# A change to a kernel

A Trainium2 kernel in Tile. Each change is traced through the code before it is run; then its result is given, and at the end why.

## The inputs

From the reference program:

~~~python
D_MODEL = 2048
BATCH = 1
SEQ = 256
DEPTH = 1
SSD_WIDTH = D_MODEL
SSD_HEADDIM = 64
SSD_HEADS = SSD_WIDTH // SSD_HEADDIM
SSD_GROUPS = 4
SSD_STATE = 128
SSD_CONV_K = 3
SSD_CHUNK = 128
SC_WIDTH = D_MODEL
SC_GROUPS = 32
SC_CONV_K = 3
MIX_WIDTH = SSD_WIDTH + SC_WIDTH
XBC_WIDTH = SSD_WIDTH + 2 * SSD_GROUPS * SSD_STATE
IN_COLS = SSD_WIDTH + XBC_WIDTH + 2 * SSD_HEADS + 3 * SC_WIDTH
PEER_HEADS = 8
N_KEYS = 128
N_EXPERTS = N_KEYS * N_KEYS
PEER_TOPK = 16
D_QUERY = 512
PEER_TOKEN_BLOCK = 128
DEEPNORM_ALPHA = (2.0 * DEPTH) ** 0.25
DEEPNORM_BETA = (8.0 * DEPTH) ** -0.25
NORM_EPS = 1e-5
DT_MIN = 0.001
DT_MAX = 0.1
A_MIN = 1.0
A_MAX = 16.0
kernel_name = 'hymba_bissd_shortconv_peer_deepnorm_adaln'
_drawn_inputs = setup_inputs
def setup_inputs(seed: int = 0) -> dict:
    key = jax.random.key(seed)
    ks = jax.random.split(key, 24)
    f32 = jnp.float32
    L = DEPTH
    def nrm(k, shape, std):
        return jax.random.normal(k, shape, f32) * std
    def dt_bias(k):
        dt = jnp.exp(jax.random.uniform(k, (L, SSD_HEADS), f32, math.log(DT_MIN), math.log(DT_MAX)))
        return dt + jnp.log(-jnp.expm1(-dt))
    return {
        'x': nrm(ks[0], (BATCH, SEQ, D_MODEL), 1.0),
        'c': nrm(ks[1], (BATCH, D_MODEL), 1.0),
        'w_ada': nrm(ks[2], (L, D_MODEL, 6 * D_MODEL), D_MODEL ** -0.5),
        'b_ada': nrm(ks[3], (L, 6 * D_MODEL), 0.01),
        'w_in': nrm(ks[4], (L, D_MODEL, IN_COLS), D_MODEL ** -0.5),
        'conv_ssd_w': nrm(ks[5], (L, SSD_CONV_K, XBC_WIDTH), SSD_CONV_K ** -0.5),
        'conv_ssd_b': nrm(ks[6], (L, XBC_WIDTH), 0.01),
        'dt_bias_f': dt_bias(ks[7]),
        'dt_bias_b': dt_bias(ks[8]),
        'a_log_f': jnp.log(jax.random.uniform(ks[9], (L, SSD_HEADS), f32, A_MIN, A_MAX)),
        'a_log_b': jnp.log(jax.random.uniform(ks[10], (L, SSD_HEADS), f32, A_MIN, A_MAX)),
        'd_skip': 1.0 + nrm(ks[11], (L, SSD_HEADS), 0.02),
        'ssd_norm_g': 1.0 + nrm(ks[12], (L, SSD_WIDTH), 0.02),
        'short_conv_w': nrm(ks[13], (L, SC_CONV_K, SC_WIDTH), SC_CONV_K ** -0.5),
        'sc_norm_g': 1.0 + nrm(ks[14], (L, SC_WIDTH), 0.02),
        'w_out': nrm(ks[15], (L, MIX_WIDTH, D_MODEL), DEEPNORM_BETA * MIX_WIDTH ** -0.5),
        'ln1_g': 1.0 + nrm(ks[16], (L, D_MODEL), 0.02),
        'ln1_b': nrm(ks[17], (L, D_MODEL), 0.01),
        'w_query': nrm(ks[18], (L, D_MODEL, PEER_HEADS * D_QUERY), D_MODEL ** -0.5),
        'sub_keys': nrm(ks[19], (L, PEER_HEADS, 2, N_KEYS, D_QUERY // 2), (D_QUERY // 2) ** -0.5),
        'expert_u': nrm(ks[20], (L, N_EXPERTS, D_MODEL), D_MODEL ** -0.5),
        'expert_v': nrm(ks[21], (L, N_EXPERTS, D_MODEL), DEEPNORM_BETA),
        'ln2_g': 1.0 + nrm(ks[22], (L, D_MODEL), 0.02),
        'ln2_b': nrm(ks[23], (L, D_MODEL), 0.01),
    }
def setup_inputs(seed=0):
    import zlib
    import numpy as np
    out = dict(_drawn_inputs(seed))
    spreads = {}
    factors = {'conv_ssd_b': 6.164,
     'd_skip': 19.173,
     'ssd_norm_g': 3.68,
     'sc_norm_g': 3.991,
     'ln2_g': 7.794,
     'ln2_b': 16.216,
     'ln1_b': 2.725}
    for name, (base, spread) in spreads.items():
        noise = np.random.default_rng([zlib.crc32(name.encode()), seed]).standard_normal(out[name].shape)
        drawn = base * np.exp(spread * noise) if base else spread * noise
        out[name] = jnp.asarray(drawn.astype(out[name].dtype))
    for name, factor in factors.items():
        out[name] = (out[name] * factor).astype(out[name].dtype)
    return out
~~~

## The kernel

This version passes the check below. Lines that stand in the diff are not repeated here, as marked.

~~~python
from contextlib import ExitStack
import concourse.bass as bass
import concourse.tile as tile
from concourse import mybir
from concourse._compat import with_exitstack
F32 = mybir.dt.float32
F32R = mybir.dt.float32r
BF16 = mybir.dt.bfloat16
U32 = mybir.dt.uint32
I32 = mybir.dt.int32
AF = mybir.ActivationFunctionType
ALU = mybir.AluOpType
AX = mybir.AxisListType
PSUM = bass.MemoryType.PSUM
DRAM = bass.MemoryType.DRAM
P = 128
S = 256
D = 2048
ND = D // P
NE = 128
ALPHA = 2.0 ** 0.25
# ... lines 22 to 27 stand in the diff
    nc = tc.nc
    V, A, G, T = nc.vector, nc.scalar, nc.gpsimd, nc.tensor
    def dump(name, ap):
        if dbg and name in dbg:
            nc.sync.dma_start(dbg[name], ap)
    def pool(stack, name, bufs=1, **kw):
        return stack.enter_context(tc.tile_pool(name=name, bufs=bufs, reuse_waits="tile", **kw))
    const = pool(ctx, "const")
    stream = pool(ctx, "stream", 3)
    dram = ctx.enter_context(tc.tile_pool(name="dram", bufs=1, space=DRAM))
    acs_d = dram.tile([64, S], F32, name="acs_d")
    ax_d = dram.tile([ND, P, S], F32, name="ax_d")
    gel_d = dram.tile([STAGE, P, S], F32, name="gel_d")
    ident = const.tile([P, P], F32, name="ident")
    iota = const.tile([P, P], F32, name="iota")
    G.iota(iota, pattern=[[1, P]], base=0, channel_multiplier=0, allow_small_or_imprecise_dtypes=True)
    ones = const.tile([P, P], F32, name="ones")
    V.memset(ones, 1.0)
    eps_t = const.tile([P, 1], F32, name="eps_t")
    V.memset(eps_t, EPS)
    sc = const.tile([P, ND], F32, name="sc")
    badaT = const.tile([P, 6, ND], F32, name="badaT")
# ... lines 50 to 57 stand in the diff
            A.activation(hi, raw, AF.Copy)
            lo = pool.tile([P, 1024], F32R, name="lo", tag="lo")[:, :width]
# ... lines 60 to 68 stand in the diff
        T.matmul(ps, wh, ml, start=False, stop=False)
        T.matmul(ps, wl, mh, start=False, stop=stop)
    def proj(pss, srcs, mh, ml, nk, pool=stream):
        for g in range(nk // 8):
            for ps, src in zip(pss, srcs):
                wh, wl = wsplit(src[:, g * 1024:(g + 1) * 1024], pool)
                for i in range(8):
                    k = g * 8 + i
                    mm3(ps, wh[:, i], wl[:, i], mh[:, k], ml[:, k], k == 0, k == nk - 1)
    def split(hi, lo, x):
        A.activation(hi, x, AF.Copy)
        V.tensor_tensor(lo, x, hi.bitcast(F32), op=ALU.subtract)
    def rsqrt(r, v, t):
# ... lines 82 to 91 stand in the diff
            else:
                V.scalar_tensor_tensor(acc[:, cs], w, sc[:, j:j + 1], acc[:, cs], op0=ALU.mult, op1=ALU.add)
    def ada_cols(pm, part, acc, m0=0):
        n = acc.shape[1] // P
        ps = pm.tile([P, 512], F32, name="ps_ac", tag="pm")[:, :n]
        for m in range(n):
            T.matmul(ps[:, m:m + 1], acc[:, m * P:(m + 1) * P], ones[:, 0:1], start=True, stop=True)
        V.scalar_tensor_tensor(mod[:, part, m0:m0 + n], ps, 1.0 if part in (1, 4) else 0.0,
                               badaT[:, part, m0:m0 + n], op0=ALU.add, op1=ALU.add)
    class Norm:
        def __init__(self, pool, pm, rT):
            self.pool, self.pm, self.rT = pool, pm, rT
            self.s, self.aS, self.aQ = (pool.tile([P, S], F32, name=n) for n in ("ln_s", "ln_a", "ln_q"))
        def total(self, x):
            ps = self.pm.tile([P, 512], F32, name="ps_ln", tag="pm")[:, :S]
            T.matmul(ps, ones, x, start=True, stop=True)
            return ps
        def add(self, d):
            r = self.rT[:, d]
            if d == 0:
                A.activation(self.s, self.total(r), AF.Copy, scale=1.0 / P)
            V.tensor_tensor(r, r, self.s, op=ALU.subtract)
            if d == 0:
                V.tensor_copy(self.aS, r)
                A.activation(self.aQ, r, AF.Square)
            else:
                sq = self.pool.tile([P, S], F32, name="ln_sq", tag="ln_sq", bufs=2)
                A.activation(sq, r, AF.Square)
                V.tensor_tensor(self.aS, self.aS, r, op=ALU.add)
                V.tensor_tensor(self.aQ, self.aQ, sq, op=ALU.add)
        def finish(self):
            dl, v, t, rs = (self.pool.tile([P, S], F32, name=n) for n in ("ln_d", "ln_v", "ln_t", "ln_r"))
            A.activation(dl, self.total(self.aS), AF.Copy, scale=1.0 / D)
            A.activation(v, self.total(self.aQ), AF.Identity, scale=1.0 / D, bias=eps_t)
            A.activation(t, dl, AF.Square)
            V.tensor_tensor(v, v, t, op=ALU.subtract)
            A.activation(rs, v, AF.Ln)
            A.activation(rs, rs, AF.Exp, scale=-0.5)
            rsqrt(rs, v, t)
            return dl, rs
    st2 = ExitStack()
    stR = ExitStack()
# ... lines 134 to 160 stand in the diff
    jp = prm.tile([P, P], I32, name="jp")
    G.iota(jp, pattern=[[1, P]], base=0, channel_multiplier=-1)
    V.tensor_scalar(ident, jp, 0.0, None, op0=ALU.is_equal)
    msk = prm.tile([P, 4, P], F32, name="msk")
    for k, op in enumerate((ALU.is_ge, ALU.is_le, ALU.is_lt, ALU.is_gt)):
        V.tensor_scalar(msk[:, k], jp, 0.0, None, op0=op)
    triF, triB, strF, strB = (msk[:, k] for k in range(4))
    bones = prm.tile([P, P], F32, name="bones")
    V.memset(bones, 0.0)
    V.memset(bones[:64, :64], 1.0)
    V.memset(bones[64:, 64:], 1.0)
    V.tensor_scalar(cw, cw, 0.5, None, op0=ALU.mult)
    V.tensor_scalar(cb, cb, 0.5, None, op0=ALU.mult)
    H = 64
    acT = prm.tile([P, 2, H], F32, name="acT")
    lnT = prm.tile([P, 2, H], F32, name="lnT")
    offT = prm.tile([P, H], F32, name="offT")
    st0 = ExitStack()
# ... lines 179 to 214 stand in the diff
    from collections import deque
    later = deque()
    def ada_rest():
        for part in (2, 3, 4):
            acc = ada.tile([P, D], F32, name="adacc", tag="adacc", bufs=1)
            for j in range(ND):
                ada_step(ada, part, j, acc)
                if j < ND - 1:
                    yield
            ada_cols(ada_ps[0], part, acc)
            yield
    ada_ps = [pm]
    rest = ada_rest()
    state = {"j": 0, "a": 0}
    def background(n):
        for _ in range(n):
            while later:
                try:
                    next(later[0])
                    break
                except StopIteration:
                    later.popleft()
    def inproj():
        j = state["j"]
        state["j"] += 1
        if j < 14:
            return first[j // 2][:, j % 2]
# ... lines 242 to 248 stand in the diff
        return ps
    def conv(src, w, b, dst):
        A.activation(dst, src, AF.Identity, scale=w[:, 1:2], bias=0.0 if b is None else b)
        V.scalar_tensor_tensor(dst[:, 1:], src[:, :S - 1], w[:, 0:1], dst[:, 1:], op0=ALU.mult, op1=ALU.add)
        V.scalar_tensor_tensor(dst[:, :S - 1], src[:, 1:], w[:, 2:3], dst[:, :S - 1], op0=ALU.mult, op1=ALU.add)
    def conv_silu(src, k, dst):
        u = tmp("t0")
        conv(src, cw[:, k], cb[:, k:k + 1], u)
        th = tmp("t1")
        A.activation(th, u, AF.Tanh)
        V.scalar_tensor_tensor(dst, th, 1.0, u, op0=ALU.add, op1=ALU.mult)
    def rms(ss, n, ys, gs, chunk):
        v, r, t = tmp("t2"), tmp("t3"), tmp("t4")
        A.activation(v, ss, AF.Identity, scale=1.0 / n, bias=eps_t)
        A.activation(r, v, AF.Ln)
        A.activation(r, r, AF.Exp, scale=-0.5)
        rsqrt(r, v, t)
        for i, (y, g) in enumerate(zip(ys, gs)):
            V.scalar_tensor_tensor(y, y, g, r, op0=ALU.mult, op1=ALU.mult)
            split(yh[:, chunk + i], yl[:, chunk + i], y)
    ps = inproj()
    dt, xr, u, q = (tmp(t)[:H] for t in ("t1", "t2", "t3", "t4"))
    V.tensor_scalar(xr, ps[:H], dtb, None, op0=ALU.add)
    A.activation(u, xr, AF.Abs)
    A.activation(u, u, AF.Exp, scale=-1.0)
    V.tensor_scalar(q, u, 2.0, None, op0=ALU.add)
    V.reciprocal(q, q)
    V.tensor_tensor(u, u, q, op=ALU.mult)
    V.tensor_tensor(q, u, u, op=ALU.mult)
    V.tensor_scalar(dt, q, 1.0 / 15, 1.0 / 13, op0=ALU.mult, op1=ALU.add)
    for k in (11, 9, 7, 5, 3, 1):
        V.tensor_tensor(dt, dt, q, op=ALU.mult)
        V.tensor_scalar(dt, dt, 1.0 / k, None, op0=ALU.add)
    V.scalar_tensor_tensor(dt, dt, 2.0, u, op0=ALU.mult, op1=ALU.mult)
    V.scalar_tensor_tensor(dt, xr, 0.0, dt, op0=ALU.max, op1=ALU.add)
    dump("dt", dt)
    aneg = prm.tile([H, 1], F32, name="aneg")
    A.activation(aneg, alog, AF.Exp)
    V.tensor_scalar(xr, dt, aneg, -1.0, op0=ALU.mult, op1=ALU.mult)
    V.tensor_scalar(u, dt, 1e-37, None, op0=ALU.max)
    A.activation(u, u, AF.Ln)
    adT = tmp("t0", (P, 2, P))[:, :, :H]
    for c in range(2):
        pt = pm.tile([P, 2, H], F32, name="ps_t", tag="pm")
        T.transpose(pt[:, 0], u[:, c * P:(c + 1) * P], ident[:H, :H])
        T.transpose(pt[:, 1], xr[:, c * P:(c + 1) * P], ident[:H, :H])
        V.tensor_copy(lnT[:, c], pt[:, 0])
        V.tensor_copy(adT[:, c], pt[:, 1])
    for c in range(2):
        pt = pm.tile([P, H], F32, name="ps_t", tag="pm")
        T.matmul(pt[:, :32], triF, adT[:, c, :32], start=True, stop=True)
        T.matmul(pt[:, 32:], triB, adT[:, c, 32:], start=True, stop=True)
        V.tensor_copy(acT[:, c], pt)
    pt = pm.tile([P, H], F32, name="ps_t", tag="pm")
    T.matmul(pt[:, :32], strF, adT[:, 0, :32], start=True, stop=True)
    T.matmul(pt[:, 32:], strB, adT[:, 1, 32:], start=True, stop=True)
    V.tensor_tensor(offT[:, :32], pt[:, :32], lnT[:, 0, :32], op=ALU.add)
    V.tensor_tensor(offT[:, 32:], pt[:, 32:], lnT[:, 1, 32:], op=ALU.add)
    pt = pm.tile([H, 2, 2, P], F32, name="ps_t", tag="pm")
    for c in range(2):
        T.matmul(pt[:, 0, c], adT[:, c], triF, start=True, stop=True)
        T.matmul(pt[:, 1, c], adT[:, c], triB, start=True, stop=True)
    acr = tmp("t1", (P, 2, P))[:H]
    V.tensor_copy(acr[:32], pt[:32, 0])
    V.tensor_copy(acr[32:], pt[32:, 1])
# ... lines 314 to 319 stand in the diff
                T.transpose(pt[:, c], xsC[:, k, c * P:(c + 1) * P], ident)
            A.activation(xsT[:, :, k * P:(k + 1) * P], pt, AF.Copy)
        yield
        cb6 = tmp("cb6", (P, 6, P), 1)
        for c in range(2):
            pt = pm.tile([P, S], F32, name="ps_cb", tag="pm")
            T.matmul(pt, Bc[:, c * P:(c + 1) * P], Cc, start=True, stop=True)
            V.tensor_tensor(cb6[:, 1 + 3 * c], pt[:, c * P:(c + 1) * P], triF, op=ALU.mult)
# ... lines 328 to 334 stand in the diff
                bct = tmp(f"bc{dr}", (P, 2, S), 1)
                nc.sync.dma_start(bct, bass.AP(tensor=acs_d.tensor,
# ... lines 337 to 343 stand in the diff
                E = tmp("E", (P, 6, P))
# ... lines 345 to 369 stand in the diff
        gc = tmp("t0")
        A.activation(gc, inproj(), AF.Copy)
        V.tensor_tensor(gc, inproj(), gc, op=ALU.mult)
        y = tmp("cv")
        conv(gc, scw[:, j], None, y)
# ... lines 375 to 383 stand in the diff
        conv_silu(inproj(), 20 + g, Cc)
        zs = tmp("zs", (P, 4, S))
        for k in range(4):
            ps = inproj()
            zh = tmp("t0")
            A.activation(zh, ps, AF.Copy, scale=0.5)
            th = tmp("t1")
            A.activation(th, ps, AF.Tanh, scale=0.5)
            V.scalar_tensor_tensor(zs[:, k], th, 1.0, zh, op0=ALU.add, op1=ALU.mult)
        xsC = tmp("xsC", (P, 4, S))
        for k in range(4):
            conv_silu(inproj(), 4 * g + k, xsC[:, k])
        later.append(ssd(g, Bc, Cc, zs, xsC))
        if g == 0:
            short_conv(0)
    for j in range(1, 16):
        short_conv(j)
    while later:
        background(1)
    dump("yh", yh.bitcast(F32))
    st1.close()
    stK = ExitStack()
    wk = pool(stK, "wk2", side="right")
    axp = pool(st2, "axp")
    stP = ExitStack()
    po = pool(stP, "po", 6, space=PSUM)
    pm = pool(stP, "pm2", 2, space=PSUM)
    ada_ps[0] = pm
    rT = wk.tile([P, ND, S], F32, name="rT")
    axT = axp.tile([P, ND, S], F32, name="axT")
    nc.sync.dma_start(axT, I["xT"])
    A.activation(axT, axT, AF.Copy, scale=ALPHA)
    ln = Norm(wk, pm, rT)
    def out_chunk(d, ps):
        V.scalar_tensor_tensor(rT[:, d], ps, mod[:, 2, d:d + 1], axT[:, d], op0=ALU.mult, op1=ALU.add)
        ln.add(d)
        for _ in range(2):
            next(rest, None)
    for d0, d1 in [(0, 4)] + [(d, d + 1) for d in range(4, ND)]:
        pss = [po.tile([P, S], F32, name="ps_o", tag="po") for _ in range(d0, d1)]
        proj(pss, [I["w_out"][d] for d in range(d0, d1)], yh, yl, 32)
        for d in range(d0, d1):
            out_chunk(d, pss[d - d0])
    for _ in rest:
        pass
    hA = wk.tile([P, ND], F32, name="hA")
    hB = wk.tile([P, ND], F32, name="hB")
    V.tensor_tensor(hA, lnp[:, 0], mod[:, 4], op=ALU.mult)
    V.tensor_tensor(hB, lnp[:, 1], mod[:, 4], op=ALU.mult)
    V.tensor_tensor(hB, hB, mod[:, 3], op=ALU.add)
    g1a = wk.tile([P, 2, ND], F32, name="g1a")
    V.tensor_scalar(g1a, lnp[:, 0:2], ALPHA, None, op0=ALU.mult)
    dl, rs = ln.finish()
    for d in range(ND):
        r = rT[:, d]
        V.tensor_tensor(r, r, dl, op=ALU.subtract)
        t = wk.tile([P, S], F32, name="t_h", tag="t_h", bufs=3)
        V.scalar_tensor_tensor(t, r, hA[:, d:d + 1], rs, op0=ALU.mult, op1=ALU.mult)
        A.activation(h2h[:, d], t, AF.Identity, bias=hB[:, d:d + 1])
        V.scalar_tensor_tensor(h2l[:, d], t, hB[:, d:d + 1], h2h[:, d].bitcast(F32), op0=ALU.add, op1=ALU.subtract)
    def residual():
        for d in range(ND):
            r = rT[:, d]
            V.tensor_tensor(r, r, rs, op=ALU.mult)
            A.activation(r, r, AF.Identity, scale=g1a[:, 0, d:d + 1], bias=g1a[:, 1, d:d + 1])
            nc.sync.dma_start(ax_d[d], r)
            yield
    keep = residual()
    stP.close()
    st2.close()
    eTp = pool(ctx, "eTp")
    eT = eTp.tile([P, 3, S], F32, name="eT")
    st3 = ExitStack()
    big = pool(st3, "big3")
    wk3 = pool(st3, "wk3", 2)
    s3 = pool(st3, "s3", 5)
    pq = pool(st3, "pq", 6, space=PSUM)
    psc = pool(st3, "psc", 2, space=PSUM)
    sk = big.tile([P, 8, 2, 2, NE], F32, name="sk")
    nc.sync.dma_start(sk, I["sub_keys"])
    iota16 = iota[:, :16]
    esT = [big.tile([P, 3, 8, 16], F32, name=f"es{tb}") for tb in range(2)]
    def top16(vals, idx, s, n, tag):
        s2 = wk3.tile([P, n], F32, name="tk" + tag, tag="tk" + tag)
        V.max(vals[:, 0:8], s)
        V.max_index(idx[:, 0:8], vals[:, 0:8], s)
        V.match_replace(s2, vals[:, 0:8], s, NEG)
        V.max(vals[:, 8:16], s2)
        V.max_index(idx[:, 8:16], vals[:, 8:16], s2)
    for h in range(8):
        qt = wk3.tile([P, 4, S], F32, name="qt", tag="qt")
        pss = [pq.tile([P, S], F32, name="ps_q", tag="pq") for _ in range(4)]
        for k in (range(0, 4, 4) if h == 0 else range(4)):
            n = 4 if h == 0 else 1
            proj(pss[k:k + n], [I["w_query"][4 * h + k + i] for i in range(n)], h2h, h2l, ND, s3)
        for k in range(4):
            A.activation(qt[:, k], pss[k], AF.Copy)
        for _ in range(2):
            next(keep, None)
        for tb in range(2):
            ts = slice(tb * P, (tb + 1) * P)
            pt = psc.tile([P, 2, NE], F32, name="ps_s", tag="pm")
            for hf in range(2):
                for dc in range(2):
                    T.matmul(pt[:, hf], qt[:, hf * 2 + dc, ts], sk[:, h, hf, dc], start=(dc == 0), stop=(dc == 1))
            s = wk3.tile([P, 2, NE], F32, name="s", tag="s")
            A.activation(s, pt, AF.Copy)
            vv = wk3.tile([P, 2, 16], F32, name="vv", tag="vv")
            ii = wk3.tile([P, 2, 16], U32, name="ii", tag="ii")
            for hf in range(2):
                top16(vv[:, hf], ii[:, hf], s[:, hf], NE, "a")
            fi = wk3.tile([P, 2, 16], F32, name="fi", tag="fi")
            V.tensor_copy(fi, ii)
            cand = wk3.tile([P, 16, 16], F32, name="cand", tag="cand")
            V.tensor_tensor(cand, vv[:, 0].unsqueeze(2).to_broadcast([P, 16, 16]),
                            vv[:, 1].unsqueeze(1).to_broadcast([P, 16, 16]), op=ALU.add)
            sv = wk3.tile([P, 16], F32, name="sv", tag="sv")
            fl = wk3.tile([P, 16], U32, name="fl", tag="fl")
            top16(sv, fl, cand.rearrange("p a b -> p (a b)"), 256, "b")
            fd = wk3.tile([P, 2, 16], U32, name="fd", tag="fd")
            V.tensor_scalar(fd[:, 0], fl, 4, None, op0=ALU.logical_shift_right)
            V.tensor_scalar(fd[:, 1], fl, 15, None, op0=ALU.bitwise_and)
            ff = wk3.tile([P, 2, 16], F32, name="ff", tag="ff")
            V.tensor_copy(ff, fd)
            for hf in range(2):
                eq = wk3.tile([P, 16, 16], F32, name="eq", tag="eq")
                V.tensor_tensor(eq, ff[:, hf].unsqueeze(2).to_broadcast([P, 16, 16]),
                                iota16.unsqueeze(1).to_broadcast([P, 16, 16]), op=ALU.is_equal)
                V.tensor_tensor(eq, eq, fi[:, hf].unsqueeze(1).to_broadcast([P, 16, 16]), op=ALU.mult)
                V.tensor_reduce(esT[tb][:, hf, h], eq, axis=AX.X, op=ALU.add)
            nm = wk3.tile([P, 1], F32, name="nm", tag="nm")
            V.tensor_scalar(nm, sv[:, 0:1], -1.0, None, op0=ALU.mult)
            ex = wk3.tile([P, 16], F32, name="ex", tag="ex")
            sm = wk3.tile([P, 1], F32, name="sm", tag="sm")
            A.activation(ex, sv, AF.Exp, bias=nm, accum_out=sm)
            V.reciprocal(sm, sm)
            V.tensor_scalar(esT[tb][:, 2, h], ex, sm, None, op0=ALU.mult)
    for tb in range(2):
        pt = psc.tile([P, 3, P], F32, name="ps_e", tag="pm")
        for k in range(3):
            T.transpose(pt[:, k], esT[tb][:, k].rearrange("p h k -> p (h k)"), ident)
        V.tensor_copy(eT[:, :, tb * P:(tb + 1) * P], pt)
    dump("eT", eT)
    for _ in keep:
        pass
    st3.close()
    stK.close()
    gp = pool(ctx, "gp")
    GA = gp.tile([P, NE, S], F32, name="GA")
    with ExitStack() as p4:
        wk = pool(p4, "wk4", 2)
        pu = pool(p4, "pu", 4, space=PSUM)
# ... lines 536 to 553 stand in the diff
        for e2 in range(STAGE):
            ge = act_chunk(e2)
            nc.sync.dma_start(gel_d[e2], ge)
            while done * STAGE < 64 * (e2 + 1):
                gate_group(done)
                done += 1
        for e2 in range(STAGE, NE):
            ge = act_chunk(e2)
# ... lines 562 to 568 stand in the diff
    stR.close()
    with ExitStack() as p5:
        wk = pool(p5, "wk5", side="right")
# ... lines 572 to 585 stand in the diff
                    n += 1
        def out_chunk(d):
            ax = wk.tile([P, S], F32, name="ax", tag="ax", bufs=2)
# ... lines 589 to 611 stand in the diff
        for d in range(ND):
            r = rT[:, d]
            V.tensor_tensor(r, r, dl, op=ALU.subtract)
            V.scalar_tensor_tensor(r, r, lnp[:, 2, d:d + 1], rs, op0=ALU.mult, op1=ALU.mult)
            A.activation(r, r, AF.Identity, bias=lnp[:, 3, d:d + 1])
            if d % 4 == 3:
                nc.sync.dma_start(out[:, d - 3:d + 1], rT[:, d - 3:d + 1])
def _layout(inp):
    import numpy as np
    n = {k: np.asarray(v) for k, v in inp.items()}
    r = {}
# ... lines 623 to 641 stand in the diff
    for g in range(4):
        starts += [B + P * g, C + P * g]
        starts += [z + P * (4 * g + k) for k in range(4)]
        starts += [xs + P * (4 * g + k) for k in range(4)]
        if g == 0:
            starts += [gc, v, gb]
    for j in range(1, 16):
        starts += [gc + P * j, v + P * j, gb + P * j]
    w = np.zeros((89, P, ND, P), wi.dtype)
    rows = wi.reshape(ND, P, -1).transpose(1, 0, 2)
# ... lines 652 to 662 stand in the diff
    ev = n["expert_v"][0].reshape(NE, NE, D).transpose(1, 0, 2)
    r["v1"] = ev[:, :, :NV * P].reshape(NE, NE, 2, NV * P // 2).transpose(0, 2, 1, 3)
    r["v2"] = ev[:, :, NV * P:].reshape(NE // 2, 2, NE, 512).transpose(0, 2, 1, 3).reshape(NE // 2, NE, 1024)
    return {k: np.ascontiguousarray(v) for k, v in r.items()}
def kernel(**inputs):
    import numpy as np
    import concourse.bacc as _bacc
    import concourse.tile as _tile
    from concourse import mybir as _mybir
    from concourse.bass_utils import run_bass_kernel_spmd as _run
    nc = _bacc.Bacc("TRN2", target_bir_lowering=False, num_devices=1)
    arrays, args = {}, {}
    for name, a in _layout(inputs).items():
        arrays[f"in_{name}_dram"] = a
        args[name] = nc.dram_tensor(f"in_{name}_dram", a.shape, _mybir.dt.from_np(a.dtype), kind="ExternalInput").ap()
    out = nc.dram_tensor("out_0_dram", (P, ND, S), F32, kind="ExternalOutput").ap()
    with _tile.TileContext(nc) as tc:
        layer_kernel(tc, args, out)
    r = _run(nc, [arrays], core_ids=[0])
    o = r.results[0]["out_0_dram"]
    return np.ascontiguousarray(o.transpose(2, 1, 0)).reshape(1, S, D)
~~~

## The check

Each version is built for the chip and then run in the instruction-level simulator with its race detector on. The run must end, and the outputs must be finite and agree with the reference within bounds. A version can fail by a data race, a semaphore race, a deadlock, NaN or inf, wrong values, a read of memory that it has not written, or a refusal by the build. The simulator fills memory that was never written with NaN and refuses most reads of bytes that still belong to an earlier tile. Tile gives a tile its slot at its first write; tiles of one tag take their slots in the order in which the code first writes them, while other ready work may be reordered; a deadlock over slots is found when the kernel is built.

## Change 1, to the kernel above

~~~diff
--- before.py
+++ after.py
@@ -22,6 +22,7 @@
 EPS = 1e-5
 NEG = -3.0e38
 STAGE = 40
+GROUPS = (4, 4, 4, 2, 2)
 NV = 12
 @with_exitstack
 def layer_kernel(ctx, tc, I, out, dbg=None):
@@ -50,8 +51,9 @@
     nc.sync.dma_start(badaT, I["b_adaT"])
     mod = const.tile([P, 6, ND], F32, name="mod")
     lnp = const.tile([P, 4, ND], F32, name="lnp")
-    def wsplit(src, pool=stream, width=1024):
-        with tc.high_priority(offset=600):
+    nc.sync.dma_start(lnp, I["lnp"])
+    def wsplit(src, pool=stream, width=1024, ahead=600):
+        with tc.high_priority(offset=ahead):
             raw = pool.tile([P, 1024], F32, name="raw", tag="raw")[:, :width]
             nc.sync.dma_start(raw, src)
             hi = pool.tile([P, 1024], F32R, name="hi", tag="hi")[:, :width]
@@ -60,9 +62,7 @@
             V.tensor_tensor(lo, raw, hi.bitcast(F32), op=ALU.subtract)
         c = lambda t: t.rearrange("p (k c) -> p k c", c=P)
         return c(hi), c(lo)
-    zero = const.tile([P, 512], BF16, name="zero")
-    V.memset(zero, 0.0)
-    def clear(bank):
+    def clear(zero, bank):
         T.matmul(bank.rearrange("p a t -> p (a t)"), zero[:, :P], zero, start=True, stop=False)
     def mm3(ps, wh, wl, mh, ml, start, stop):
         T.matmul(ps, wh, mh, start=start, stop=False)
@@ -82,10 +82,10 @@
         A.activation(t, r, AF.Square)
         V.scalar_tensor_tensor(t, t, -0.5, v, op0=ALU.mult, op1=ALU.mult)
         V.scalar_tensor_tensor(r, t, 1.5, r, op0=ALU.add, op1=ALU.mult)
-    def ada_step(pool, part, j, acc, tag="adaw"):
+    def ada_step(pool, part, j, acc, bufs=None):
         for half in range(2):
             cs = slice(half * 1024, (half + 1) * 1024)
-            w = pool.tile([P, 1024], F32, name="adaw", tag=tag)
+            w = bufs[half] if bufs else pool.tile([P, 1024], F32, name="adaw", tag="adaw")
             nc.sync.dma_start(w, I["w_ada1"][part - 2, j, :, cs])
             if j == 0:
                 V.tensor_scalar(acc[:, cs], w, sc[:, 0:1], None, op0=ALU.mult)
@@ -134,27 +134,22 @@
     h2p = pool(stR, "h2p", side="right")
     h2h = h2p.tile([P, ND, S], F32R, name="h2h")
     h2l = h2p.tile([P, ND, S], F32R, name="h2l")
-    yp = pool(st2, "yp")
-    yh = yp.tile([P, 32, S], F32R, name="yh")
-    yl = yp.tile([P, 32, S], F32R, name="yl")
-    ada = pool(st2, "ada", 2)
     st1 = ExitStack()
-    prm = pool(st1, "prm")
-    def load(name, shape):
-        t = prm.tile(shape, F32, name="p_" + name)
-        nc.sync.dma_start(t, I[name])
-        return t
-    cT = load("cT", [P, ND])
-    dtb = load("dt_bias", [64, 1])
-    alog = load("a_log", [64, 1])
-    cw = load("conv_w", [P, 24, 3])
-    cb = load("conv_b", [P, 24])
-    scw = load("sc_w", [P, 16, 3])
-    dsk = load("d_skip", [P, 16])
-    sng = load("ssd_g", [P, 16])
-    scg = load("sc_g", [P, 16])
-    for k, n in enumerate(("ln1_g", "ln1_b", "ln2_g", "ln2_b")):
-        nc.sync.dma_start(lnp[:, k], I[n])
+    prm = pool(st2, "prm")
+    par = prm.tile([P, 210], F32, name="par")
+    nc.sync.dma_start(par, I["par"])
+    at = 0
+    def load(n, shape=None):
+        nonlocal at
+        t = par[:, at:at + n]
+        at += n
+        return t if shape is None else t.rearrange("p (a b) -> p a b", a=shape)
+    dtb, alog = load(1)[:64], load(1)[:64]
+    cT = load(16)
+    cw = load(72, 24)
+    cb = load(24)
+    scw = load(48, 16)
+    dsk, sng, scg = load(16), load(16), load(16)
     A.activation(sc, cT, AF.Tanh, scale=0.5)
     V.tensor_scalar(cT, cT, 0.5, None, op0=ALU.mult)
     V.scalar_tensor_tensor(sc, sc, 1.0, cT, op0=ALU.add, op1=ALU.mult)
@@ -179,36 +174,49 @@
     pj = pm = pool(st1, "pm", 4, space=PSUM)
     bank = (("pj", 3),) * 3 + (("pm", 4),) * 3 + (("ss", 1),)
     first = [pm.tile([P, 2, S], F32, name=f"ps0_{i}", tag=t, bufs=n) for i, (t, n) in enumerate(bank)]
-    w0 = pool(st0, "w0")
+    w0 = pool(st0, "w0", 2)
+    s0 = pool(st0, "s0", 4)
+    zero = w0.tile([P, 512], BF16, name="zero", bufs=1)
+    V.memset(zero, 0.0)
     for b in first:
-        clear(b)
-    for q in range(4):
+        clear(zero, b)
+    d0 = 0
+    for q, n in enumerate(GROUPS):
+        acc = w0.tile([P, 2, 512], F32, name="acc0", tag="acc0")[:, :, :n * P]
+        m = 8 // n
+        for jg in range(ND // m):
+            w = w0.tile([P, 2048], F32, name="adaw0", tag="adaw0", bufs=6)
+            at = d0 * 2 * P * ND + jg * 2048
+            nc.sync.dma_start(w, I["w_ada0"][:, at:at + 2048])
+            w = w.rearrange("p (m a c) -> p m a c", m=m, a=2)
+            for i in range(m):
+                j = jg * m + i
+                if j == 0:
+                    V.tensor_scalar(acc, w[:, i], sc[:, 0:1], None, op0=ALU.mult)
+                else:
+                    V.scalar_tensor_tensor(acc, w[:, i], sc[:, j:j + 1], acc, op0=ALU.mult, op1=ALU.add)
         for part in (1, 0):
-            acc = w0.tile([P, 512], F32, name="acc0", tag="acc0", bufs=2)
-            for jg in range(4):
-                w = w0.tile([P, 4, 512], F32, name="adaw0", tag="adaw0", bufs=4)
-                nc.sync.dma_start(w, I["w_ada0"][q, part, :, jg * 4:jg * 4 + 4])
-                for i in range(4):
-                    j = jg * 4 + i
-                    if j == 0:
-                        V.tensor_scalar(acc, w[:, i], sc[:, 0:1], None, op0=ALU.mult)
-                    else:
-                        V.scalar_tensor_tensor(acc, w[:, i], sc[:, j:j + 1], acc, op0=ALU.mult, op1=ALU.add)
-            ada_cols(pm, part, acc, 4 * q)
-        xt = w0.tile([P, 4, S], F32, name="xt", tag="xt", bufs=2)
-        nc.sync.dma_start(xt, I["xT"][:, 4 * q:4 * q + 4])
-        for i in range(4):
-            d = 4 * q + i
+            ada_cols(pm, part, acc[:, part], d0)
+        xt = w0.tile([P, 4, S], F32, name="xt", tag="xt")[:, :n]
+        nc.sync.dma_start(xt, I["xT"][:, d0:d0 + n])
+        for i in range(n):
+            d = d0 + i
             V.tensor_scalar(xt[:, i], xt[:, i], mod[:, 1, d:d + 1], mod[:, 0, d:d + 1], op0=ALU.mult, op1=ALU.add)
-        split(h2h[:, 4 * q:4 * q + 4], h2l[:, 4 * q:4 * q + 4], xt)
+        split(h2h[:, d0:d0 + n], h2l[:, d0:d0 + n], xt)
         for jj in range(7):
-            wh, wl = wsplit(I["w_in0"][q, jj])
+            at = d0 * 14 * P + jj * 2 * n * P
+            wh, wl = wsplit(I["w_in0"][:, at:at + 2 * n * P], s0, 2 * n * P, ahead=0)
             for e in range(2):
-                for i in range(4):
-                    d = 4 * q + i
-                    mm3(first[jj][:, e], wh[:, 4 * e + i], wl[:, 4 * e + i], h2h[:, d], h2l[:, d],
+                for i in range(n):
+                    d = d0 + i
+                    mm3(first[jj][:, e], wh[:, n * e + i], wl[:, n * e + i], h2h[:, d], h2l[:, d],
                         False, d == ND - 1 and e == 1)
+        d0 += n
     st0.close()
+    yp = pool(st2, "yp")
+    yh = yp.tile([P, 32, S], F32R, name="yh")
+    yl = yp.tile([P, 32, S], F32R, name="yl")
+    ada = pool(st2, "ada", 2)
     wk = pool(st1, "wk", 2)
     def tmp(tag, shape=(P, S), bufs=2):
         return wk.tile(list(shape), F32, name=tag, tag=tag, bufs=bufs)
@@ -242,7 +250,7 @@
         ps = pj.tile([P, S], F32, name="ps_in", tag="pj", bufs=3)
         proj([ps], [I["w_in1"][j - 14]], h2h, h2l, ND)
         background(2)
-        n = (j - 13) * 8 // 30 if j < 44 else 8 + (j - 43) * 24 // 45
+        n = (j - 13) * 12 // 30 if j < 44 else 12 + (j - 43) * 26 // 45
         while state["a"] < n:
             next(rest, None)
             state["a"] += 1
@@ -314,6 +322,7 @@
     nc.sync.dma_start(acs_d, acr.rearrange("h c t -> h (c t)"))
     def ssd(g, Bc, Cc, zs, xsC):
         xsT = tmp("xsT", (P, 2, 512), 1)
+        yield
         for k in range(4):
             pt = pm.tile([P, 2, P], F32, name="ps_x", tag="pm")
             for c in range(2):
@@ -328,7 +337,6 @@
             V.tensor_tensor(cb6[:, 5 * c], pt[:, c * P:(c + 1) * P], triB, op=ALU.mult)
             A.activation(cb6[:, 2 + c], pt[:, (1 - c) * P:(2 - c) * P], AF.Copy)
         yield
-        ss = pm.tile([P, S], F32, name="ps_ss", tag="ss", bufs=1)
         for k in range(4):
             bcs = []
             for dr in range(2):
@@ -337,7 +345,7 @@
                                                offset=acs_d.offset + (dr * 32 + g * 8 + k * 2) * S,
                                                ap=[[0, P], [S, 2], [1, S]]))
                 bcs.append(bct)
-            py = pm.tile([P, S], F32, name="ps_y", tag="pm")
+            Es = []
             for e in range(2):
                 hl = 2 * k + e
                 h = 8 * g + hl
@@ -345,25 +353,35 @@
                 for c in range(2):
                     for dr, o in ((0, 1 + 3 * c), (1, 5 * c)):
                         hd = slice(dr * 32 + h, dr * 32 + h + 1)
-                        A.activation(E[:, o], bcs[dr][:, e, c * P:(c + 1) * P], AF.Relu, scale=-1.0,
-                                     bias=acT[:, c, hd])
-                        A.activation(E[:, o], E[:, o], AF.Exp, scale=-1.0, bias=lnT[:, c, hd])
+                        V.tensor_scalar(E[:, o], bcs[dr][:, e, c * P:(c + 1) * P], acT[:, c, hd], 0.0,
+                                        op0=ALU.subtract, op1=ALU.min)
+                        A.activation(E[:, o], E[:, o], AF.Exp, bias=lnT[:, c, hd])
                     A.activation(E[:, 2 + c], bcs[c][:, e, (1 - c) * P:(2 - c) * P], AF.Exp,
                                  bias=offT[:, c * 32 + h:c * 32 + h + 1])
                 V.tensor_tensor(E, E, cb6, op=ALU.mult)
                 V.tensor_tensor(E[:, 1:5:3], E[:, 1:5:3], E[:, 0:6:5], op=ALU.add)
+                Es.append(E)
+                yield
+            py = pm.tile([P, S], F32, name="ps_y", tag="pm")
+            for e in range(2):
+                hl = 2 * k + e
                 for c in range(2):
-                    T.matmul(py[e * 64:(e + 1) * 64], xsT[:, c, hl * 64:(hl + 1) * 64], E[:, 1 + 2 * c:3 + 2 * c],
-                             start=(c == 0), stop=(c == 1))
-                yield
+                    T.matmul(py[e * 64:(e + 1) * 64], xsT[:, c, hl * 64:(hl + 1) * 64],
+                             Es[e][:, 1 + 2 * c:3 + 2 * c], start=(c == 0), stop=(c == 1))
             ch = 4 * g + k
             y = xsC[:, k]
             V.scalar_tensor_tensor(y, y, dsk[:, ch:ch + 1], py, op0=ALU.mult, op1=ALU.add)
             V.tensor_tensor(y, y, zs[:, k], op=ALU.mult)
-            sq = tmp("t5")
-            A.activation(sq, y, AF.Square)
-            T.matmul(ss, ones, sq, start=(k == 0), stop=(k == 3))
+            if k == 0:
+                sq0 = tmp("cv")
+                A.activation(sq0, y, AF.Square)
+            else:
+                sq = tmp("t5")
+                A.activation(sq, y, AF.Square)
+                V.tensor_tensor(sq0, sq0, sq, op=ALU.add)
             yield
+        ss = pm.tile([P, S], F32, name="ps_ss", tag="ss", bufs=1)
+        T.matmul(ss, ones, sq0, start=True, stop=True)
         rms(ss, 512, [xsC[:, k] for k in range(4)], [sng[:, 4 * g + k:4 * g + k + 1] for k in range(4)], 4 * g)
         yield
     def short_conv(j):
@@ -375,9 +393,12 @@
         V.tensor_tensor(y, inproj(), y, op=ALU.mult)
         sq = tmp("t5")
         A.activation(sq, y, AF.Square)
-        ss = pm.tile([P, S], F32, name="ps_ss2", tag="pm")
-        T.matmul(ss, bones, sq, start=True, stop=True)
-        rms(ss, 64, [y], [scg[:, j:j + 1]], 16 + j)
+        def finish():
+            ss = pm.tile([P, S], F32, name="ps_ss2", tag="pm")
+            T.matmul(ss, bones, sq, start=True, stop=True)
+            rms(ss, 64, [y], [scg[:, j:j + 1]], 16 + j)
+            yield
+        later.append(finish())
     for g in range(4):
         Bc, Cc = tmp("Bc"), tmp("Cc")
         conv_silu(inproj(), 16 + g, Bc)
@@ -536,18 +557,25 @@
         pg = pool(p4, "pg", 3, space=PSUM)
         def gate_group(q):
             pt = pg.tile([P, 4, NE], F32, name="ps_g", tag="pg")
+            o1 = wk.tile([P, 4, NE], F32, name="o1", tag="o1", bufs=1)
+            o2 = wk.tile([P, 4, NE], F32, name="o2", tag="o2", bufs=1)
+            t0 = 4 * q
+            V.tensor_tensor(o1, iota.unsqueeze(1).to_broadcast([P, 4, NE]),
+                            eT[:, 0, t0:t0 + 4].unsqueeze(2).to_broadcast([P, 4, NE]), op=ALU.is_equal)
             for i in range(4):
-                t = 4 * q + i
-                o1 = wk.tile([P, NE], F32, name="o1", tag="o1")
-                V.tensor_scalar(o1, iota, eT[:, 0, t:t + 1], None, op0=ALU.is_equal)
-                o2 = wk.tile([P, NE], F32, name="o2", tag="o2")
-                V.tensor_scalar(o2, iota, eT[:, 1, t:t + 1], eT[:, 2, t:t + 1], op0=ALU.is_equal, op1=ALU.mult)
-                T.matmul(pt[:, i], o1, o2, start=True, stop=True)
-            A.activation(GA[:, :, 4 * q:4 * q + 4].rearrange("p e t -> p t e"), pt, AF.Copy)
+                t = t0 + i
+                last = V.tensor_scalar(o2[:, i], iota, eT[:, 1, t:t + 1], eT[:, 2, t:t + 1],
+                                       op0=ALU.is_equal, op1=ALU.mult)
+            for i in range(4):
+                m = T.matmul(pt[:, i], o1[:, i], o2[:, i], start=True, stop=True)
+                if i < 3:
+                    tc.add_manual_dep(m.ins, last.ins.name, mybir.DependencyInfo(
+                        mybir.DependencyClass.Sync, mybir.DependencyReason.DATA), reason="together")
+            A.activation(GA[:, :, t0:t0 + 4].rearrange("p e t -> p t e"), pt, AF.Copy)
         def act_chunk(e2):
             ps = pu.tile([P, S], F32, name="ps_u", tag="pu")
             proj([ps], [I["expert_u"][e2]], h2h, h2l, ND)
-            ge = wk.tile([P, S], F32, name="ge", tag="ge", bufs=3)
+            ge = wk.tile([P, S], F32, name="ge", tag="ge", bufs=2)
             A.activation(ge, ps, AF.Gelu)
             return ge
         done = 0
@@ -562,7 +590,7 @@
             V.tensor_tensor(GA[:, e2], GA[:, e2], ge, op=ALU.mult)
             if e2 - STAGE < STAGE:
                 k = e2 - STAGE
-                gb = wk.tile([P, S], F32, name="gb", tag="ge", bufs=3)
+                gb = wk.tile([P, S], F32, name="gb", tag="ge", bufs=2)
                 nc.sync.dma_start(gb, gel_d[k])
                 V.tensor_tensor(GA[:, k], GA[:, k], gb, op=ALU.mult)
         dump("A", GA)
@@ -572,14 +600,17 @@
         pv = pool(p5, "pv", 7, space=PSUM)
         rT = wk.tile([P, ND, S], F32, name="rT5")
         acc = rT[:, 8:].rearrange("p d t -> p (d t)")
+        raw5 = [rT[:, 4 * i:4 * i + 4].rearrange("p d t -> p (d t)") for i in range(2)]
         banks = [pv.tile([P, 2, S], F32, name="ps_v", tag="pv") for _ in range(7)]
         pm = pool(p5, "pm5", space=PSUM)
         ln = Norm(wk, pm, rT)
-        def value_pass(tiles, n0, e2):
-            ah = wk.tile([P, S], F32R, name="ah", tag="ah", bufs=2)
-            al = wk.tile([P, S], F32R, name="al", tag="al", bufs=2)
-            split(ah, al, GA[:, e2])
-            n = n0
+        def a_pair(e2):
+            ah = wk.tile([P, 2, S], F32R, name="ah", tag="ah", bufs=2)
+            al = wk.tile([P, 2, S], F32R, name="al", tag="al", bufs=2)
+            with tc.high_priority(offset=100):
+                split(ah, al, GA[:, e2:e2 + 2])
+            return ah, al
+        def values(e2, ah, al, tiles, n):
             for wh, wl in tiles:
                 for i in range(wh.shape[1]):
                     mm3(banks[n // 2][:, n % 2], wh[:, i], wl[:, i], ah, al, False, e2 == NE - 1 and n % 2 == 1)
@@ -589,23 +620,27 @@
             nc.sync.dma_start(ax, ax_d[d])
             V.scalar_tensor_tensor(rT[:, d], banks[d // 2][:, d % 2], mod[:, 5, d:d + 1], ax, op0=ALU.mult, op1=ALU.add)
             ln.add(d)
+        zero = wk.tile([P, 512], BF16, name="zero5")
+        V.memset(zero, 0.0)
         for b in banks:
-            clear(b)
-        g2 = iter(range(ND))
+            clear(zero, b)
         for e2 in range(NE):
-            value_pass([wsplit(I["v1"][e2, i], width=768) for i in range(2)], 0, e2)
-            if e2 % 4 == 3 and e2 < 64:
-                ada_step(stream, 5, next(g2), acc, "raw")
-                if e2 == 63:
+            if e2 % 2 == 0:
+                ah, al = a_pair(e2)
+            values(e2, ah[:, e2 % 2], al[:, e2 % 2], [wsplit(I["v1"][e2, i], width=768) for i in range(2)], 0)
+            if e2 % 7 == 6 and e2 < 112:
+                ada_step(None, 5, e2 // 7, acc, raw5)
+                if e2 // 7 == ND - 1:
                     ada_cols(pm, 5, acc)
         for d in range(NV):
             out_chunk(d)
         banks.append(pv.tile([P, 2, S], F32, name="ps_v", tag="pv"))
-        clear(banks[7])
+        clear(zero, banks[7])
         for e2 in range(0, NE, 2):
+            ah, al = a_pair(e2)
             wh, wl = wsplit(I["v2"][e2 // 2])
             for i in range(2):
-                value_pass([(wh[:, 4 * i:4 * i + 4], wl[:, 4 * i:4 * i + 4])], NV, e2 + i)
+                values(e2 + i, ah[:, i], al[:, i], [(wh[:, 4 * i:4 * i + 4], wl[:, 4 * i:4 * i + 4])], NV)
         for d in range(NV, ND):
             out_chunk(d)
         dl, rs = ln.finish()
@@ -623,19 +658,18 @@
     x = n["x"][0]
     r["xT"] = x.T.reshape(ND, P, S).transpose(1, 0, 2)
     cols = lambda v: v.reshape(-1, P).T
-    r["cT"] = cols(n["c"][0])
     r["b_adaT"] = n["b_ada"][0].reshape(6, ND, P).transpose(2, 0, 1)
     wa = n["w_ada"][0].reshape(ND, P, 6, D)
-    r["w_ada0"] = wa[:, :, :2].reshape(ND, P, 2, 4, 512).transpose(3, 2, 1, 0, 4)
+    groups = [slice(sum(GROUPS[:i]), sum(GROUPS[:i + 1])) for i in range(len(GROUPS))]
+    wa0 = wa[:, :, :2].reshape(ND, P, 2, ND, P)
+    r["w_ada0"] = np.concatenate([wa0[:, :, :, g].transpose(1, 0, 2, 3, 4).reshape(P, -1) for g in groups], axis=1)
     r["w_ada1"] = wa[:, :, 2:].transpose(2, 0, 1, 3)
-    r["dt_bias"] = np.concatenate([n["dt_bias_f"][0], n["dt_bias_b"][0]])[:, None]
-    r["a_log"] = np.concatenate([n["a_log_f"][0], n["a_log_b"][0]])[:, None]
-    r["conv_w"] = n["conv_ssd_w"][0].reshape(3, 24, P).transpose(2, 1, 0)
-    r["conv_b"] = cols(n["conv_ssd_b"][0])
-    r["sc_w"] = n["short_conv_w"][0].reshape(3, 16, P).transpose(2, 1, 0)
-    r["d_skip"] = cols(np.repeat(n["d_skip"][0], 64))
-    r["ssd_g"] = cols(n["ssd_norm_g"][0])
-    r["sc_g"] = cols(n["sc_norm_g"][0])
+    pad = lambda f, b: np.concatenate([f[0], b[0], np.zeros(64, f.dtype)])[:, None]
+    r["par"] = np.concatenate([
+        pad(n["dt_bias_f"], n["dt_bias_b"]), pad(n["a_log_f"], n["a_log_b"]), cols(n["c"][0]),
+        n["conv_ssd_w"][0].reshape(3, 24, P).transpose(2, 1, 0).reshape(P, 72), cols(n["conv_ssd_b"][0]),
+        n["short_conv_w"][0].reshape(3, 16, P).transpose(2, 1, 0).reshape(P, 48),
+        cols(np.repeat(n["d_skip"][0], 64)), cols(n["ssd_norm_g"][0]), cols(n["sc_norm_g"][0])], axis=1)
     wi = n["w_in"][0]
     z, xs, B, C, dt, gb, gc, v = 0, 2048, 4096, 4608, 5120, 5184, 7232, 9280
     starts = []
@@ -652,11 +686,10 @@
     w[0, :, :, :64] = rows[:, :, dt:dt + 64]
     for i, s in enumerate(starts):
         w[i + 1] = rows[:, :, s:s + P]
-    r["w_in0"] = w[:14].reshape(7, 2, P, 4, 4, P).transpose(3, 0, 2, 1, 4, 5).reshape(4, 7, P, 1024)
+    r["w_in0"] = np.concatenate([w[:14, :, g].transpose(1, 0, 2, 3).reshape(P, -1) for g in groups], axis=1)
     r["w_in1"] = w[14:].reshape(75, P, D)
     r["w_out"] = n["w_out"][0].reshape(32, P, ND, P).transpose(2, 1, 0, 3).reshape(ND, P, 32 * P)
-    for k in ("ln1_g", "ln1_b", "ln2_g", "ln2_b"):
-        r[k] = cols(n[k][0])
+    r["lnp"] = np.stack([cols(n[k][0]) for k in ("ln1_g", "ln1_b", "ln2_g", "ln2_b")], axis=1)
     r["w_query"] = n["w_query"][0].reshape(ND, P, 32, P).transpose(2, 1, 0, 3).reshape(32, P, D)
     r["sub_keys"] = n["sub_keys"][0].reshape(8, 2, NE, 2, P).transpose(4, 0, 1, 3, 2)
     r["expert_u"] = n["expert_u"][0].reshape(NE, NE, ND, P).transpose(1, 3, 2, 0).reshape(NE, P, D)
~~~

### Trace

**Step 1. The diff in order.**
- `GROUPS = (4, 4, 4, 2, 2)` is new. `lnp` becomes one DMA, and `wsplit` gains `ahead`.
- `zero` becomes an argument of `clear`. `ada_step` takes `bufs`.
- The parameter loads become slices of `par`. `prm` moves to `st2`, and `yp`, `ada` are opened after `st0.close()`.
- The first phase uses variable groups, pools `w0`, `s0`, and flat `w_ada0`, `w_in0`.
- The pace of `rest` in `inproj` changes.
- `ssd` gains a first `yield`. The E arithmetic goes to the Vector engine, the `py` matmuls move after both E tiles, and the sum of squares goes into `sq0 = tmp("cv")`.
- `short_conv` puts its matmul and `rms` in a deferred `finish()`.
- The gate builds `o1`, `o2` four tokens at a time with manual edges; `ge` goes to two slots.
- The last phase has `a_pair`, `raw5` and a new `zero5`. The host layout follows.

**Step 2. Parameters.** Columns used: 1+1+16+72+24+48+16+16+16 = 210, equal to `par`'s width. The host concatenation has the same order, and `pad` gives 64+64 = 128 rows. `lnp` is stacked on axis 1, [P, 4, 16], matching the tile. This closes.

**Step 3. First phase indices.** For n=4, m=2: one load is 2·2·512 = 2048 columns, and `jg` runs 8 trips, so j reaches 15. For n=2, m=4: 4·2·256 = 2048, 4 trips. The offset `d0 * 2 * P * ND` at d0=12 is 49152, and three earlier groups hold 3·16·2·512 = 49152. For `w_in0`, `d0 * 14 * P` at 12 is 21504 = 3·14·512. Group widths sum to 16. `zero` is written by its memset before `clear`. Indices agree.

**Step 4. E arithmetic.** Before: exp(-relu(acT - bc) + lnT). Now: min(bc - acT, 0), then exp(x + lnT). These are the same value. Both `py` matmul pairs still open with `start=(c == 0)`, on different partition halves. No fault.

**Step 5. Who holds `cv` and `t5` after deferral?** `tmp` has `bufs=2` by default, so each tag has two slots. `cv` now serves `y = tmp("cv")` of `short_conv` and `sq0 = tmp("cv")` of `ssd`. `t5` serves `sq` of both. In `short_conv(j)`, `y` and `sq` are now read last in `finish()`, which stands in `later` behind whatever was queued before.

`background` always advances `later[0]`, so `finish` runs only after the earlier generator is exhausted.

**Step 6. Steps of `ssd`.** Yields: 1 after `xsT`, 2 after the transposes, 3 after `cb6`. Then for each k there are two in the E loop and one after the squares: k=0 is steps 4, 5, 6; k=1 is 7, 8, 9; k=2 is 10, 11, 12; k=3 is 13, 14, 15. Step 16 is the `ss` matmul and `rms`. `sq0` is first written in step 6 and last read in step 16. The `t5` squares come in steps 9, 12 and 15.

**Step 7. First trips.** The first 14 `inproj` calls (1 for dt, 10 for g=0, 3 for `short_conv(0)`) return before `background`. So `later` = ssd(0), finish(0). In g=1 ten calls give 20 steps: 16 for ssd(0), one for finish(0), then the queue is empty. `cv` holds y0 and sq0 of ssd(0), which is two tiles in two slots. ssd(1)'s `sq0` comes after both have been released in code order. g=2 and g=3 drain ssd(1) and ssd(2) likewise. These trips close.

**Step 8. ssd(3) followed by `short_conv(1)`.** The queue is ssd(3) alone. Each `inproj` advances two steps.
- `short_conv(1)`: first call, steps 1-2; second, 3-4; then `conv` first writes y1 (`cv`). Third call, steps 5-6: step 6 writes `sq0` (`cv`). Both slots of `cv` are taken. Then `sq` of `short_conv(1)` takes a `t5` slot, and finish(1) is appended behind ssd(3).
- `short_conv(2)`: first call, steps 7-8; second, 9-10 (step 9 uses and frees the other `t5` slot). Then `conv` first writes y2, a third `cv` tile.

Question: can y1 or `sq0` be released without y2?

**Step 9. Following the two holders.** `sq0` is released by `T.matmul(ss, ones, sq0, ...)` in step 16, after `V.tensor_tensor(sq0, sq0, sq, op=ALU.add)` for k=3, whose `sq` is the `t5` tile of step 15.

`short_conv(2)`'s third call runs steps 11-12, and its own `sq = tmp("t5")` follows. Steps 13-16 come only in `short_conv(3)`'s first two calls. So in `t5` order `short_conv(2)`'s `sq` precedes k=3's `sq`. It is the square of y2, so it cannot be written before y2.

Hence: y2 needs `sq0` released; that needs k=3's `sq`; that stands after `short_conv(2)`'s `sq`; that needs y2.

The other holder, y1, is released only in finish(1). Its `rms` takes `t2`, `t3`, `t4` after ssd(3)'s `rms` in code order, and that `rms` reads `ss`, which needs `sq0` complete. It meets the same ring.

Independently, `t5`: finish(1) holds `short_conv(1)`'s `sq`, and finish(2) holds `short_conv(2)`'s. Step 15 then finds no free slot until finish(1), which is behind step 16. Both tags close a cycle.

**Step 10. Could reordering escape?** Ready work may move, but first writes within a tag keep code order, and every link above is a data dependence or such an order. The old `short_conv` ran `rms` inline, so its tiles were freed before the next was written. The cycle stands on any schedule.

**Step 11. Remaining places, briefly.**
- The gate: `last` writes `o2[:, 3]`, and matmuls 0 to 2 only gain an edge to it; matmul 3 has it by data. `o1` and `o2` in one slot serialise without a ring.
- `ge` with two slots: `ge` and `gb` alternate, each read at once.
- `raw5` covers `rT` chunks 0-7, `acc` chunks 8-15; `e2 // 7` runs 0 to 15 at e2 = 6 to 111, and `ada_cols` reads `acc` before any `out_chunk`.
- `rest`: 38 advances at most in `inproj` out of 48; `out_chunk` takes the other 10 before the loop over `rest`.
- The space total is not formed here.

**Step 12. Weighing.** The only fault found is the slot cycle on `cv` and `t5` around ssd(3), `short_conv(1)` and `short_conv(2)`. It does not depend on timing and is met when the scheduler allocates slots, during the build. The forecast is that a deadlock is reported before any value is computed.

Verdict before the run: it deadlocks (chance of passing: 4 in 100).

### Result

The version deadlocked.

~~~text
DeadlockException: Deadlock detected!
Tile cv_4605 (needed by I-4606, InstActivation from kernel.py::259) is waiting for a slot of tag 'cv' (without tag= or offset=, a tile's tag is its name) of pool 'wk' (bufs=2); all of that tag's slots are held by cv_4327, cv_4412.
Tile ps_in_5094 (needed by I-5101, InstMatmult from kernel.py::68) is waiting for a slot of tag 'pj' of pool 'pm' (bufs=3); all of that tag's slots are held by ps_in_4609, ps_in_4918, ps_in_5018.
Tile hi_5199 (needed by I-5200, InstActivation from kernel.py::60) is waiting for a slot of tag 'hi' (without tag= or offset=, a tile's tag is its name) of pool 'stream' (bufs=3); all of that tag's slots are held by hi_5097, hi_5127, hi_5169.
Tile t0_5017 (needed by I-5093, InstActivation from kernel.py::389) is waiting for a slot of tag 't0' (without tag= or offset=, a tile's tag is its name) of pool 'wk' (bufs=2); all of that tag's slots are held by t0_4417, t0_4702.
Tile raw_5314 (needed by I-5315, InstDMACopy from kernel.py::58) is waiting for a slot of tag 'raw' (without tag= or offset=, a tile's tag is its name) of pool 'stream' (bufs=3); all of that tag's slots are held by raw_5197, raw_5232, raw_5262.
Tile adaw_7199 (needed by I-7200, InstDMACopy from kernel.py::89) is waiting for a slot of tag 'adaw' (without tag= or offset=, a tile's tag is its name) of pool 'ada' (bufs=2); all of that tag's slots are held by adaw_7065, adaw_7068.
Tile adacc_7064 (needed by I-7067, InstTensorScalarPtr from kernel.py::91) is waiting for a slot of tag 'adacc' (without tag= or offset=, a tile's tag is its name) of pool 'ada' (bufs=1); all of that tag's slots are held by adacc_5007.
If the tiles on a line above must be live at the same time, raise bufs= for their tag or give some of them another tag.
  line 712, in kernel: with _tile.TileContext(nc) as tc:
~~~

## Trying a fix

Steps 8 and 9 found this ring: cv_4605 is y of `short_conv(2)`, refused because cv_4327 (y of `short_conv(1)`) and cv_4412 (`sq0` of ssd(3)) hold both slots. The t0, pj, hi, raw, adaw and adacc lines queue behind it. The repair needs three `cv` slots and no deferred `t5`.

~~~diff
--- before.py
+++ after.py
@@ -374,5 +374,5 @@
             V.tensor_tensor(y, y, zs[:, k], op=ALU.mult)
             if k == 0:
-                sq0 = tmp("cv")
+                sq0 = tmp("cv", bufs=3)
                 A.activation(sq0, y, AF.Square)
             else:
@@ -389,10 +389,10 @@
         A.activation(gc, inproj(), AF.Copy)
         V.tensor_tensor(gc, inproj(), gc, op=ALU.mult)
-        y = tmp("cv")
+        y = tmp("cv", bufs=3)
         conv(gc, scw[:, j], None, y)
         V.tensor_tensor(y, inproj(), y, op=ALU.mult)
-        sq = tmp("t5")
-        A.activation(sq, y, AF.Square)
         def finish():
+            sq = tmp("t5")
+            A.activation(sq, y, AF.Square)
             ss = pm.tile([P, S], F32, name="ps_ss2", tag="pm")
             T.matmul(ss, bones, sq, start=True, stop=True)
~~~

Three slots hold y1, `sq0` and y2; y3 follows step 16 and takes the slot of `sq0`. No `t5` tile now waits in the queue, so step 15 finds one. The third slot costs 1 KiB per partition, the size of the `zero` tile that left `const`; the phase comes to about 212,704 of about 212,800 bytes. The thin margin and the later phases, which have not run yet, are the remaining risks. Chance of passing: 85 in 100.

The patched version passed the check.

The run confirms that the patch as a whole removes the ring and that the space fits; the patched version was not run on a chip. The total of 212,704 bytes counts the tiles in the printed lines; the run shows only that the space is enough. No part of the patch was tested alone, so "The repair needs three `cv` slots and no deferred `t5`" is too strong: `sq0` under a tag of its own would also leave the `cv` ring. The patch cures the fault. It gives up the early place of `short_conv`'s square, now in `finish()`.

## Why change 1 failed

The rule that decides the case, that tiles of one tag are first written in code order, comes from the check's description. It puts ssd(3)'s last `t5` square behind that of `short_conv(2)`, and so makes `sq0` wait for a `y` that waits for a `cv` slot. The other slot is no way out: `y` of `short_conv(1)` is held until its `rms`, whose `t2`, `t3` and `t4` come behind those of ssd(3)'s `rms`, and that one needs `sq0` complete. Before the change `rms` ran inline and the squares of `ssd` went straight into `ss`, so no `cv` tile outlived its `short_conv` and `ssd` held none.

On a chip. The build stops while the instructions are being ordered, so no program exists and nothing reaches a chip.

The trace in hindsight. Steps 8 and 9 decided it, and the message confirms the holders: `y` of `short_conv(1)` and ssd(3)'s `sq0`.

Step 9 has one false part: "Step 15 then finds no free slot until finish(1), which is behind step 16. Both tags close a cycle." The `finish(1)` matmul that last reads `sq` needs only a `pm` slot. The `ps_y` tiles ahead of it do not wait for step 16, and ssd(3)'s `ss` has its own tag. So that `t5` slot can be freed early, and `t5` closes no second ring by itself; it serves as a link in the `cv` ring.

Recounted and sound: 210 columns, 49152, 21504, 16 steps of `ssd`, 38 of 48 advances. The patched version takes the square into `finish()`, so its run does not test the `t5` claim.

To carry over. When a tile's last read is deferred into a queue of generators, list for each tag the tiles alive between its first write and that read, including new users of the same tag, and follow which first writes in code order must precede the release.
